# A change to a kernel

A Trainium2 kernel in raw Bass. Each change is traced through the code before it is run; then its result is given, and at the end why.

## The inputs

From the reference program:

~~~python
D_MODEL = 1024
BATCH = 1
SEQ = 2048
DEPTH = 1
N_MIXERS = 4
N_HEADS = 16
HEAD_DIM = D_MODEL // N_HEADS
D_FF = ((8 * D_MODEL // 3 + 127) // 128) * 128
SHORT_CONV_K = 3
CONFORMER_K = 31
FFN_CONV_K = 3
FOX_Q_BLOCK = 128
MOBA_BLOCK = 256
MOBA_TOPK = 3
MOBA_Q_CHUNK = 64
ALIBI_MAX_EXP = 8.0
RMS_EPS = 1e-6
LN_EPS = 1e-5
NEG_INF = -1e30
kernel_name = 'hybrid_interleaved_conv_fox_moba_block'
_drawn_inputs = setup_inputs
def setup_inputs(seed: int = 0) -> dict:
    key = jax.random.key(seed)
    ks = iter(jax.random.split(key, 40))
    f32 = jnp.float32
    D = D_MODEL
    def w(shape, fan_in, mult=1.0):
        return jax.random.normal(next(ks), shape, f32) * (mult * fan_in ** -0.5)
    def gain(shape):
        return 1.0 + 0.02 * jax.random.normal(next(ks), shape, f32)
    def bias(shape):
        return 0.02 * jax.random.normal(next(ks), shape, f32)
    n_a, n_b, n_c, n_d = [len(range(m, DEPTH, N_MIXERS)) for m in range(N_MIXERS)]
    return {
        'x': jax.random.normal(next(ks), (BATCH, SEQ, D), f32),
        'c': jax.random.normal(next(ks), (BATCH, D), f32),
        'ln_mix_g': gain((DEPTH, D)),
        'ln_ffn_g': gain((DEPTH, D)),
        'ada_w': w((DEPTH, D, 6 * D), D, 0.5),
        'ada_b': bias((DEPTH, 6 * D)),
        'ffn_up': w((DEPTH, D, 2 * D_FF), D),
        'ffn_conv': w((DEPTH, FFN_CONV_K, D_FF), FFN_CONV_K),
        'ffn_down': w((DEPTH, D_FF, D), D_FF),
        'sc_in': w((n_a, D, 3 * D), D),
        'sc_conv': w((n_a, SHORT_CONV_K, D), SHORT_CONV_K),
        'sc_out': w((n_a, D, D), D),
        'cf_in': w((n_b, D, 2 * D), D),
        'cf_dw': w((n_b, CONFORMER_K, D), CONFORMER_K),
        'cf_dw_b': bias((n_b, D)),
        'cf_ln_g': gain((n_b, D)),
        'cf_ln_b': bias((n_b, D)),
        'cf_out': w((n_b, D, D), D),
        'fox_in': w((n_c, D, 3 * D + N_HEADS), D),
        'fox_bf': jax.random.uniform(next(ks), (n_c, N_HEADS), f32, 1.0, 4.0),
        'fox_qn': gain((n_c, HEAD_DIM)),
        'fox_kn': gain((n_c, HEAD_DIM)),
        'fox_out': w((n_c, D, D), D),
        'moba_in': w((n_d, D, 3 * D), D),
        'moba_qn': gain((n_d, HEAD_DIM)),
        'moba_kn': gain((n_d, HEAD_DIM)),
        'moba_out': w((n_d, D, D), D),
    }
def setup_inputs(seed=0):
    import zlib
    import numpy as np
    out = dict(_drawn_inputs(seed))
    spreads = {}
    factors = {'ln_mix_g': 4.511, 'ln_ffn_g': 39.138}
    for name, (base, spread) in spreads.items():
        noise = np.random.default_rng([zlib.crc32(name.encode()), seed]).standard_normal(out[name].shape)
        drawn = base * np.exp(spread * noise) if base else spread * noise
        out[name] = jnp.asarray(drawn.astype(out[name].dtype))
    for name, factor in factors.items():
        out[name] = (out[name] * factor).astype(out[name].dtype)
    return out
~~~

## The kernel

This version passes the check below. Parts that the changes do not touch are left out, as marked.

~~~python
from contextlib import ExitStack
import concourse.bass as bass
from concourse import mybir
F32 = mybir.dt.float32
F32R = mybir.dt.float32r
BF16 = mybir.dt.bfloat16
ALU = mybir.AluOpType
ACT = mybir.ActivationFunctionType
P = 128
RMS_EPS = 1e-6
HALVES = 2
BLOCK = 512
KIB = 1024
def decoder_layer(nc, x, c, ln_mix_g, ln_ffn_g, ada_w, ada_b, ffn_up, ffn_conv, ffn_down,
                  sc_in, sc_conv, sc_out, out):
    _, SEQ, D = x.shape
    F = ffn_down.shape[1]
    SPAN = SEQ // HALVES
    NK = D // P
    NF = F // P
    NB = SPAN // BLOCK
    NT = SPAN // P
    TB = BLOCK // P
# ... lines 24 to 30 left out
    UNITS = UB + UC + UP + UE + 2
# ... lines 32 to 48 left out
    ada_v = ada_w[0].rearrange("(k p) n -> k p n", p=P)
    with ExitStack() as ctx:
        arena_base = (nc.sbuf_base + 63) // 64 * 64
        arena_bytes = 204 * KIB
        ctx.enter_context(nc.sbuf_tensor("arena", [P, (arena_bytes + 64) // 4], F32))
        at = [arena_base]
# ... lines 55 to 61 left out
        h_hi = place("h_hi", [P, NB, NK, BLOCK], F32R, region(32 * KIB))
        h_lo_at = region(32 * KIB)
        h_lo = place("h_lo", [P, NB, NK, BLOCK], F32R, h_lo_at)
# ... lines 65 to 69 left out
        Y_at = region(32 * KIB)
# ... lines 71 to 77 left out
        gated = place("gated", [P, 2, BLOCK], F32, YS_at + 2 * (SPAN + 8) * 4)
        m_at = x1_at + 32 * KIB - (SPAN + 8) * 4
        m = place("m", [P, SPAN + 8], F32, m_at)
        ada_sum = place("ada_sum", [P, 2 * D], F32, x1_at + 16 * KIB)
        stage_y = place("stage_y", [P, TB, D], F32, Y_at + 16 * KIB)
# ... lines 83 to 89 stand in the diff
        square_out = place("square_out", [P, D], BF16, scratch_at)
        tmp = place("tmp", [P, BLOCK], F32, scratch_at + 2 * KIB)
        ident = place("ident", [P, P], F32, region(512))
        ones = place("ones", [P, P], F32, region(512))
        vec_rows = place("vec_rows", [P, 2, P], F32, region(1024))
        V_ADA, V_C = 0, 6 * NK
        V_GM, V_GF = V_C + NK, V_C + 2 * NK
        V_SC = V_GF + NK
        ROWS0 = V_SC + TAPS * NK
        V_FC, ROWS1 = ROWS0, TAPS * NF
        cols = place("cols", [P, ROWS0 + ROWS1], F32, region(4 * (ROWS0 + ROWS1)))
        cond = place("cond", [P, NK], F32, region(32))
        scale_c = place("scale_c", [P, 2, NK], F32, region(64))
        shift_c = place("shift_c", [P, 2, NK], F32, region(64))
        mod_tmp = place("mod_tmp", [P, NK], F32, region(32))
# ... lines 105 to 108 left out
        m_halo = place("m_halo", [P, NK, 2], F32, region(NK * 8))
        u_halo = place("u_halo", [P, NF, 2], F32, region(NF * 8))
        ps = ctx.enter_context(nc.psum_tensor("ps", [P, 8, BLOCK], F32))
        def sem(name):
            return ctx.enter_context(nc.semaphore(name))
        vec_loaded, gate_bias_loaded = sem("vec_loaded"), sem("gate_bias_loaded")
        const_made, ident_zeroed = sem("const_made"), sem("ident_zeroed")
        vec_transposed, cols_made, cond_made = sem("vec_transposed"), sem("cols_made"), sem("cond_made")
        ada_loaded = [sem(f"ada_loaded{i}") for i in range(8)]
        ada_used, mod_reduced, mod_made = sem("ada_used"), sem("mod_reduced"), sem("mod_made")
        mod_step = sem("mod_step")
        raw_loaded = [sem(f"raw_loaded{i}") for i in range(2)]
        w_hi_made, w_ready, w_used, gate_folded = sem("w_hi_made"), sem("w_ready"), sem("w_used"), sem("gate_folded")
        load_turns, split_turns = sem("load_turns"), sem("split_turns")
        x_staged = [sem(f"x_staged{i}") for i in range(NT)]
        squared, rstd_made, rstd_step = sem("squared"), sem("rstd_made"), sem("rstd_step")
# ... lines 125 to 130 stand in the diff
        mixer_done, mixer_scaled, x1_made = sem("mixer_done"), sem("mixer_scaled"), sem("x1_made")
        x1_loaded = [sem(f"x1_loaded{i}") for i in range(NB)]
        up_done, u_tapped, ffn_conv_step = sem("up_done"), sem("u_tapped"), sem("ffn_conv_step")
        convolved, silu_made, gated_made = sem("convolved"), sem("silu_made"), sem("gated_made")
# ... lines 135 to 153 stand in the diff
        block = ctx.enter_context(nc.Block())
        @block.sync
# ... lines 156 to 166 stand in the diff
                    sp.wait_ge(w_ready, n - 1)
                    sp.sem_inc(load_turns, 1)
                sp.dma_start(raw[:, r, :] if len(src.shape) == 2 else
                             raw[:, r, :].rearrange("p (a b) -> p a b", a=src.shape[1]),
                             src).then_inc(raw_loaded[r], 16)
            def sc_in_stripe(chunk, j):
                return sc_in_v[:, :, bass.ds(((j + 1) % 3) * D + chunk * P, P)]
            def up_stripe(chunk, j):
                return up_v[:, :, bass.ds(j * F + chunk * P, P)]
            def load_x(h, t):
                if h > 0 and t == 0:
                    sp.wait_ge(up_done, 2 * ITEMS * h)
                if h > 0 and t == TB:
                    sp.wait_ge(down_done, DOWNS * (GROUPS * h - 1))
                sp.dma_start(stage_of(0, t), x_t[NT * h + t]).then_inc(x_staged[t], 16)
# ... lines 182 to 188 left out
            for h in range(HALVES):
                U = UNITS * h
                if h == 0:
                    rows(vec_rows[V_ADA:V_C, 0, :], ada_b[0])
                    rows(vec_rows[V_C:V_GM, 0, :], c[0])
                    rows(vec_rows[V_GM:V_GF, 0, :], ln_mix_g[0])
# ... lines 195 to 208 stand in the diff
                    load_ada(1, range(4, 8))
                    load_raw(1, sc_in_stripe(1, 2), 5)
                    for j in range(6, 9):
                        load_raw(j % 2, sc_in_stripe(j // 3, j % 3), j)
# ... lines 213 to 221 left out
                if h == 0:
                    sp.wait_ge(mod_made, len(VECTORS))
                else:
                    sp.wait_ge(out_stored, 16 * NT * h)
                load_residual(h, 0)
                for i in range(UC):
                    dh, s = divmod(i, NK // 2)
                    load_raw(i % 2, sc_out_v[:, 2 * s:2 * s + 2, dh * BLOCK:(dh + 1) * BLOCK], U + C0 + i)
                    if i == 4:
                        sp.wait_ge(y_made, NK * NB * (h + 1))
# ... lines 232 to 256 left out
        def _(pool):
# ... lines 258 to 265 left out
            def split(n, n2, slot, used, gate=None):
                r, m = n2
                pool.wait_ge(raw_loaded[r], 16 * (m + 1))
                if used is not None:
                    pool.wait_ge(w_used, used)
                if gate is not None:
                    pool.tensor_tensor(raw[:, r, :], raw[:, r, :], gate_row[:, 1, :], ALU.mult).then_inc(gate_folded, 1)
                    pool.wait_ge(gate_folded, gate)
                pool.sem_inc(split_turns, 1)
                pool.tensor_scalar(w_hi[:, slot, :], raw[:, r, :], 1.0, 1.0, ALU.mult, ALU.mult).then_inc(w_hi_made, 1)
                pool.wait_ge(w_hi_made, n + 1)
                pool.tensor_tensor(w_lo[:, slot, :], raw[:, r, :], w_hi[:, slot, :].bitcast(F32),
                                   ALU.subtract).then_inc(w_ready, 1)
            def take_rstd(h, stage, t):
                i = tile_index(h, stage, t)
                pool.wait_ge(squared, i + 1)
                pool.tensor_scalar(mean_sq[:, i:i + 1], sumsq[:, i:i + 1], 1.0 / D, RMS_EPS,
# ... lines 283 to 297 stand in the diff
                split(U + i + extra, (i % 2, (U + i) // 2 + extra_raw), slot_of(i), used, gate)
            for h in range(HALVES):
                U = UNITS * h
# ... lines 301 to 317 stand in the diff
                        split_at(U, i, 6 * pair, 3 * pair)
                for i in range(C0, P0):
                    split_at(U, i)
                take_rstd(h, 1, 0)
# ... lines 322 to 337 left out
                if h == 0:
                    pool.wait_ge(mod_made, len(VECTORS))
# ... lines 340 to 348 left out
        def _(act):
            def square(h, stage, t):
                i = tile_index(h, stage, t)
                if stage == 0:
                    act.wait_ge(x_staged[t], 16 * (h + 1))
                    src = stage_of(stage, t)
                else:
                    act.wait_ge(x1_made, 2 * NT * h + NT + t + 1)
                    src = x1[:, t, :]
                if i > 0:
                    act.wait_ge(squared, i)
                act.activation(square_out[:], src, ACT.Square, accum_out=sumsq[:, i:i + 1]).then_inc(squared, 1)
            def norm(h, stage, t):
                i = tile_index(h, stage, t)
# ... lines 363 to 381 stand in the diff
                    act.activation(y[:, bass.ds(chunk, 1), b * BLOCK:(b + 1) * BLOCK],
                                   m[:, 2 + b * BLOCK:2 + (b + 1) * BLOCK].unsqueeze(1), ACT.Copy,
                                   scale=cols[:, bass.ds(V_SC + 2 * NK + chunk, 1)]).then_inc(m_tapped, 1)
            def make_y_hi(h, n):
                dh, grp, s = n // 8, n // 4 % 2, n % 4
                if n < 2:
                    act.wait_ge(y_made, NB * (NK * h + NK - 1))
                elif n == 3:
                    act.wait_ge(y_made, NB * NK * (h + 1) - 1)
                elif n == 4:
                    act.wait_ge(y_made, NB * NK * (h + 1))
# ... lines 393 to 396 left out
            def ffn_item(h, q, qe, chunk, chunk_e, b, par, j):
# ... lines 398 to 404 left out
                if b == NB - 1 and h + 1 < HALVES:
                    act.activation(u_halo[:, bass.ds(ce, 1), :].rearrange("p a b -> p (a b)"),
                                   ps[:, u_bank, BLOCK - 2:BLOCK], ACT.Copy)
                act.activation(gated[:, pp, :], ps[:, u_bank, :], ACT.Copy,
                               scale=cols[:, bass.ds(V_FC + 2 * NF + ce, 1)]).then_inc(u_tapped, 1)
                act.wait_ge(convolved, Q + 1)
# ... lines 411 to 416 stand in the diff
            act.wait_ge(cols_made, 1)
            act.activation(cond[:], cols[:, V_C:V_GM], ACT.Silu).then_inc(cond_made, 1)
            def norm_block(h, stage, t0):
                square(h, stage, t0)
                for t in range(t0 + 1, t0 + TB):
                    square(h, stage, t)
# ... lines 423 to 428 stand in the diff
            norm_block(0, 0, TB)
# ... lines 430 to 436 stand in the diff
                square(h, 1, 0)
                square(h, 1, 1)
                norm(h, 1, 0)
                make_y_hi(h, 14)
# ... lines 441 to 461 left out
                if h + 1 < HALVES:
# ... lines 463 to 467 left out
                        norm(h + 1, 0, TB + t - 1)
                        square(h + 1, 0, TB + t)
                    norm(h + 1, 0, NT - 1)
                    for t in range(TB, NT):
# ... lines 472 to 489 stand in the diff
                dve.wait_ge(mod_reduced, v + 1)
                if kind == "gate":
                    dve.wait_ge(gate_bias_loaded, 32)
                    dve.tensor_tensor(gate_row[:, which, 0:BLOCK], ps[:, sum_bank(v), :], gate_row[:, which, 0:BLOCK], ALU.add)
                    dve.tensor_tensor(gate_row[:, which, BLOCK:D], ps[:, sum_bank(v) + 1, :], gate_row[:, which, BLOCK:D],
                                      ALU.add).then_inc(mod_made, 1)
# ... lines 496 to 522 stand in the diff
                def yb(b):
                    return y[:, bass.ds(chunk, 1), b * BLOCK:(b + 1) * BLOCK].rearrange("p a n -> p (a n)")
                halo = m_halo[:, bass.ds(chunk, 1), :].rearrange("p a n -> p (a n)")
# ... lines 526 to 532 stand in the diff
                    dve.wait_ge(m_tapped, N + NB * chunk + b + 1)
                    dve.scalar_tensor_tensor(out=yb(b), in0=m[:, 1 + b * BLOCK:1 + (b + 1) * BLOCK], scalar=tap(1),
                                             in1=yb(b), op0=ALU.mult, op1=ALU.add).then_inc(conv_step, 1)
                if h + 1 < HALVES:
                    dve.tensor_copy(halo, m[:, SPAN:SPAN + 2])
                for b in range(NB):
                    dve.wait_ge(conv_step, 2 * N + 2 * NB * chunk + b + 1)
                    dve.scalar_tensor_tensor(out=yb(b), in0=m[:, b * BLOCK:(b + 1) * BLOCK], scalar=tap(0),
                                             in1=yb(b), op0=ALU.mult, op1=ALU.add).then_inc(conv_step, 1)
                if last:
                    make_y_lo(h, 0)
# ... lines 544 to 550 stand in the diff
                dve.wait_ge(y_hi_made, 16 * h + n + 1)
                dve.tensor_tensor(y_lo[:, n % 2], y[:, 2 * s:2 * s + 2, grp * BLOCK:(grp + 1) * BLOCK],
                                  y_hi[:, n % 2].bitcast(F32), ALU.subtract).then_inc(y_split, 1)
            def residual(h, group):
                dh, grp = divmod(group, 2)
                cut = slice(dh * BLOCK, (dh + 1) * BLOCK)
                if h == 0 and group == 0:
                    dve.wait_ge(mod_made, len(VECTORS))
                if dh == 0:
                    dve.wait_ge(x1_loaded[grp], 16 * (h + 1))
                for i in range(TB):
# ... lines 562 to 566 left out
                    dve.tensor_tensor(tmp[:], ps[:, 4 + i, :], gate_row[:, 0, cut], ALU.mult).then_inc(mixer_scaled, 1)
                    dve.wait_ge(mixer_scaled, n + 1)
                    dve.tensor_tensor(x1[:, t, cut], tmp[:], x1[:, t, cut], ALU.add).then_inc(x1_made, 1)
            def ffn_item(h, q, qe, chunk, chunk_e, b, par, j):
# ... lines 571 to 577 left out
                dve.scalar_tensor_tensor(out=g, in0=us[:, j, 1 + b * BLOCK:1 + (b + 1) * BLOCK], scalar=tap(1),
                                         in1=g, op0=ALU.mult, op1=ALU.add).then_inc(ffn_conv_step, 1)
                dve.wait_ge(ffn_conv_step, Q + 1)
                dve.scalar_tensor_tensor(out=g, in0=us[:, j, b * BLOCK:(b + 1) * BLOCK], scalar=tap(0),
                                         in1=g, op0=ALU.mult, op1=ALU.add).then_inc(convolved, 1)
                dve.wait_ge(silu_made, Q + 1)
                dve.wait_ge(up_done, 2 * Q + 2)
                dve.tensor_tensor(g, ps[:, 2 * pp + 1, :], g, ALU.mult).then_inc(gated_made, 1)
                dve.wait_ge(mid_hi_made, Q + 1)
                cut = slice(b * BLOCK, (b + 1) * BLOCK)
                dve.tensor_tensor(mid_lo[par][:, j, cut], g, mid_hi[par][:, j, cut].bitcast(F32),
                                  ALU.subtract).then_inc(mid_ready, 1)
            def add_down(h, g, ge, next_a=False):
                N = DOWNS * (GROUPS * h + g + ge)
                for r in range(DOWNS):
                    t, dh = divmod(r, 2)
                    cut = slice(dh * BLOCK, (dh + 1) * BLOCK)
                    dve.wait_ge(down_done, N + r + 1)
                    dve.tensor_tensor(x1[:, t, cut], ps[:, 4 + r % 4, :], x1[:, t, cut], ALU.add).then_inc(down_added, 1)
                    if next_a and dh == 1 and t in NEXT_A:
                        modulate(h + 1, 0, NEXT_A.index(t))
            dve.sem_inc(down_added, 4)
            dve.wait_ge(const_made, 1)
# ... lines 601 to 609 stand in the diff
            for h in range(HALVES):
                if h == 0:
# ... lines 612 to 618 stand in the diff
                    with dve.Fori(4, NK - 1) as chunk:
                        stage_b(h, chunk)
                else:
                    dve.wait_ge(out_stored, 16 * NT * h)
                    with dve.Fori(0, NK - 1) as chunk:
# ... lines 624 to 650 left out
        def _(pe):
            def products(bank, pairs, start=True, stop=True, gone=(), first_done=None):
                last = len(pairs) - 1
                gone = list(gone)
                for i, ((s_hi, s_lo), (v_hi, v_lo)) in enumerate(pairs):
                    a = pe.matmul(ps[:, bank, :], s_hi, v_hi, start=start and i == 0, stop=False)
                    b = pe.matmul(ps[:, bank, :], s_hi, v_lo, start=False, stop=False)
                    op = pe.matmul(ps[:, bank, :], s_lo, v_hi, start=False, stop=stop and i == last)
                    if i == 0:
                        for done, signal in zip((a, b), gone):
                            done.then_inc(signal, 1)
# ... lines 662 to 690 stand in the diff
                    for i in range(2):
                        op = pe.matmul(ps[:, sum_bank(v) + i, :], ones[:], part[:, i * BLOCK:(i + 1) * BLOCK],
                                       start=True, stop=True)
                else:
                    for k in range(NK):
# ... lines 696 to 701 stand in the diff
                for j in range(3):
                    pe.wait_ge(w_ready, UNITS * h + 3 * chunk + j + 1)
# ... lines 704 to 714 stand in the diff
                slot = slot_of(C0 + 4 * dh + s)
                gone = [y_used] if n > 0 else [w_used]
                if n > 0 and (n - 1) // 4 % 2 == 1:
                    gone.append(w_used)
                if grp == 0:
                    pe.wait_ge(w_ready, UNITS * h + C0 + 4 * dh + s + 1)
                pe.wait_ge(y_split, 16 * h + n + 1)
                for i in range(TB):
                    if s == 0 and n > 0:
                        pe.wait_ge(x1_made, 16 * h + n - TB + i + 1)
                    cut = slice(i * P, (i + 1) * P)
# ... lines 726 to 731 left out
            def up_part(h, q, qe, i, ie, j, b, gone):
                if j == 0 and q >= 2:
                    pe.wait_ge(gated_made, ITEMS * h + q + qe - 1)
                if b == 0:
                    pe.wait_ge(w_ready, UNITS * h + i + ie + 1)
                project(slot_of(i), b, 2 * (q % 2) + j, (w_used,) if gone else ()).then_inc(up_done, 1)
            def down(h, g, ge, i, ie, par, next_a=False):
                N = DOWNS * (GROUPS * h + g + ge)
                slots = slot_of(i), slot_of(i + 1)
                pe.wait_ge(w_ready, UNITS * h + i + ie + 2)
                pe.wait_ge(mid_ready, ITEMS * h + 4 * (g + ge) + 4)
                for r in range(DOWNS):
                    t, dh = divmod(r, 2)
                    cut = slice(t * P, (t + 1) * P)
                    pe.wait_ge(down_added, N + r + 1)
                    products(4 + r % 4, [((mid_hi[par][:, j, cut], mid_lo[par][:, j, cut]),
                                          (w_hi[:, slots[j], dh * BLOCK:(dh + 1) * BLOCK],
                                           w_lo[:, slots[j], dh * BLOCK:(dh + 1) * BLOCK])) for j in range(2)],
                             gone=(w_used,) if r == 0 else (),
                             first_done=w_used if r == DOWNS - 1 else None).then_inc(down_done, 1)
# ... lines 752 to 754 left out
                        transpose_tile(h + 1, 0, NEXT_A.index(t))
            pe.wait_ge(const_made, 1)
            pe.wait_ge(vec_loaded, 16 * 6)
            pe.transpose(ps[:, 2, 0:ROWS0], vec_rows[0:ROWS0, 0, :], ident[0:ROWS0, 0:ROWS0])
# ... lines 759 to 774 stand in the diff
                    with pe.Fori(4, NK) as chunk:
                        stage_b(h, chunk)
                else:
                    stage_b(h, 0, True)
# ... lines 779 to 788 left out
                pe.wait_ge(h_ready, tile_index(h, 1, TB - 1) + 1)
# ... lines 790 to 829 left out
~~~

## The check

Each version is built for the chip and then run in the instruction-level simulator with its race detector on. The run must end, and the outputs must be finite and agree with the reference within bounds. A version can fail by a data race, a semaphore race, a deadlock, NaN or inf, wrong values, a read of memory that it has not written, or a refusal by the build. The simulator fills memory that was never written with NaN and refuses most reads of bytes that still belong to an earlier tile.

## Change 1, to the kernel above

~~~diff
--- before.py
+++ after.py
@@ -83,7 +83,7 @@
         stage_h = place("stage_h", [P, TB, D], F32, h_lo_at + 16 * KIB)
         ada_tile = [place(f"ada_tile{i}", [P, 2 * D], F32, start + (i % 2) * 8 * KIB)
                     for i, start in enumerate((YS_at, YS_at, x1_at, x1_at,
-                                               arena_base, arena_base, arena_base + 16 * KIB, arena_base + 16 * KIB))]
+                                               Y_at, Y_at, arena_base + 16 * KIB, arena_base + 16 * KIB))]
         gate_row = place("gate_row", [P, 2, D], F32, region(8 * KIB))
         scratch_at = region(4 * KIB)
         c_copy = place("c_copy", [P, NB, BLOCK], F32, scratch_at)
@@ -125,6 +125,8 @@
         normed, transposed = sem("normed"), sem("transposed")
         modulated, modulated_act = sem("modulated"), sem("modulated_act")
         h_hi_made, h_ready = sem("h_hi_made"), sem("h_ready")
+        early_transposed, early_modulated = sem("early_transposed"), sem("early_modulated")
+        early_modulated_act, early_hi_made, early_ready = sem("early_modulated_act"), sem("early_hi_made"), sem("early_ready")
         proj_done, c_copied, m_made = sem("proj_done"), sem("c_copied"), sem("m_made")
         m_tapped, conv_step, y_made = sem("m_tapped"), sem("conv_step"), sem("y_made")
         y_hi_made, y_split, y_used = sem("y_hi_made"), sem("y_split"), sem("y_used")
@@ -135,19 +137,28 @@
         mid_hi_made, mid_ready = sem("mid_hi_made"), sem("mid_ready")
         down_done, down_added, out_stored = sem("down_done"), sem("down_added"), sem("out_stored")
         VECTORS = [("shift", 0), ("scale", 0), ("gate", 0), ("shift", 1), ("scale", 1), ("gate", 1)]
-        PAIRS = 3
         def ada_place(p, k):
-            return (k, 1) if p == 0 else (k % 4, 2 * p + k // 4)
+            return (k, None) if p == 0 else (k % 4, 2 * p + k // 4 + 1)
+        def ada_count(p, k):
+            return 2 * NK + NK * (p - 1) + k
+        def half_of_pair(t, f):
+            return t[:, f * D:(f + 1) * D].rearrange("p (v n) -> p v n", v=2)
         def tile_index(h, stage, t):
             return 2 * NT * h + NT * stage + t
         def stage_of(stage, t):
             return (stage_h if t < TB else stage_y)[:, t % TB, :]
-        def banks_of(h, stage, t):
+        def by_halves(h, stage, t):
+            return h == 0 and stage == 0 and t < TB
+        def bank_of(h, stage, t, k):
+            if by_halves(h, stage, t):
+                return t
             if h == 0 and stage == 0:
-                return 2 * (t if t < TB else t % 2)
-            return (4 if stage == 1 and t >= TB else 0) + 2 * (t % 2)
+                return ((2, 3), (1, 5))[t % 2][k // 4]
+            return (4 if stage == 1 and t >= TB else 0) + 2 * (t % 2) + k // 4
+        def proj_count(h, chunk, j, b, first=False):
+            return 2 * 3 * NK * h + 2 * 3 * chunk + (3 * b + j if first else 2 * j + b) + 1
         def sum_bank(v):
-            return 6 + v if v < 2 else 2
+            return 7 if v < 2 else 2
         ITEMS = NF * NB
         DOWNS = 2 * NT
         NEXT_A = (0, 1, 2, 3, 5, 6, 7)
@@ -156,11 +167,15 @@
         def _(sp):
             def rows(dst, src):
                 sp.dma_start(dst, src.rearrange("(r n) -> r n", n=P)).then_inc(vec_loaded, 16)
+            def load_first_ada(f, ks):
+                for k in ks:
+                    src = ada_v[k][:, 0:2 * D].rearrange("p (v n) -> p v n", v=2)
+                    sp.dma_start(half_of_pair(ada_tile[k], f),
+                                 src[:, :, f * BLOCK:(f + 1) * BLOCK]).then_inc(ada_loaded[k], 16)
             def load_ada(p, ks):
                 for k in ks:
                     i, _ = ada_place(p, k)
-                    if p > 0:
-                        sp.wait_ge(ada_used, NK * p + k - 3 if p > 1 or k >= 4 else NK)
+                    sp.wait_ge(ada_used, ada_count(p, k) - 4 + 1)
                     sp.dma_start(ada_tile[i][:], ada_v[k][:, 2 * p * D:2 * (p + 1) * D]).then_inc(ada_loaded[i], 16)
             def load_raw(r, src, n):
                 if not (isinstance(n, int) and n < 2):
@@ -195,14 +210,16 @@
                     rows(vec_rows[V_GF:V_SC, 0, :], ln_ffn_g[0])
                     rows(vec_rows[V_SC:ROWS0, 0, :], sc_conv[0].rearrange("a n -> (a n)"))
                     rows(vec_rows[0:ROWS1, 1, :], ffn_conv[0].rearrange("a n -> (a n)"))
-                    load_ada(0, range(NK))
+                    load_first_ada(0, range(NK - 1))
                     load_raw(0, sc_in_stripe(0, 0), 0)
+                    load_first_ada(0, [NK - 1])
+                    load_raw(1, sc_in_stripe(0, 1), 1)
+                    load_first_ada(1, range(NK))
                     for t in range(TB, NT):
                         load_x(h, t)
-                    load_raw(1, sc_in_stripe(0, 1), 1)
+                    load_raw(0, sc_in_stripe(0, 2), 2)
                     for i, v in enumerate((2, 5)):
                         sp.dma_start(gate_row[:, i, :], ada_b[:, v * D:(v + 1) * D].broadcast_to([P, D])).then_inc(gate_bias_loaded, 16)
-                    load_raw(0, sc_in_stripe(0, 2), 2)
                     load_ada(1, range(4))
                     load_raw(1, sc_in_stripe(1, 0), 3)
                     load_raw(0, sc_in_stripe(1, 1), 4)
@@ -283,15 +300,20 @@
                                    ALU.mult, ALU.add).then_inc(rstd_step, 1)
                 pool.wait_ge(rstd_step, i + 1)
                 pool.tensor_tensor(rstd[:, i:i + 1], mean_sq[:, i:i + 1], minus_half[:], ALU.pow).then_inc(rstd_made, 1)
-            def make_h_lo(h, stage, t):
+            def make_h_lo(h, stage, t, early=False):
                 i = tile_index(h, stage, t)
                 b, tt = divmod(t, TB)
                 cut = slice(tt * P, tt * P + P)
-                pool.wait_ge(h_hi_made, i + 1)
+                ks = range(NK)
+                if by_halves(h, stage, t):
+                    ks = range(NK // 2) if early else range(NK // 2, NK)
+                pool.wait_ge(early_hi_made if early else h_hi_made, i + 1)
                 if t >= TB:
                     pool.wait_ge(h_ready, i)
-                pool.tensor_tensor(h_lo[:, b, :, cut], stage_of(stage, t).rearrange("p (k n) -> p k n", k=NK),
-                                   h_hi[:, b, :, cut].bitcast(F32), ALU.subtract).then_inc(h_ready, 1)
+                ks = slice(ks[0], ks[-1] + 1)
+                pool.tensor_tensor(h_lo[:, b, ks, cut], stage_of(stage, t).rearrange("p (k n) -> p k n", k=NK)[:, ks],
+                                   h_hi[:, b, ks, cut].bitcast(F32), ALU.subtract
+                                   ).then_inc(early_ready if early else h_ready, 1)
             def split_at(U, i, extra=0, extra_raw=0, gate=None):
                 o = occupant_of(i)
                 used = None if U + o < 0 else U + o + 1 + extra
@@ -301,17 +323,21 @@
                 for t in range(TB):
                     take_rstd(h, 0, t)
                 split_at(U, 0)
+                if h == 0:
+                    for t in range(TB):
+                        make_h_lo(h, 0, t, early=True)
                 split_at(U, 1)
-                if h == 0:
-                    for t in range(TB, NT):
-                        take_rstd(h, 0, t)
                 for t in range(TB):
                     make_h_lo(h, 0, t)
                     if h > 0:
                         take_rstd(h, 0, TB + t)
+                if h == 0:
+                    for t in range(TB, NT):
+                        take_rstd(h, 0, t)
+                    split_at(U, 2)
                 for t in range(TB, NT):
                     make_h_lo(h, 0, t)
-                for i in range(2, 6):
+                for i in range(3 if h == 0 else 2, 6):
                     split_at(U, i)
                 with pool.Fori(0, NK // 2 - 1) as pair:
                     for i in range(6, 12):
@@ -363,19 +389,21 @@
                 act.wait_ge(rstd_made, i + 1)
                 src = stage_of(stage, t) if stage == 0 else x1[:, t, :]
                 act.activation(stage_of(stage, t), src, ACT.Copy, scale=rstd[:, i:i + 1]).then_inc(normed, 1)
-            def modulate(h, stage, t):
+            def modulate(h, stage, t, early=False):
                 i = tile_index(h, stage, t)
-                bank = banks_of(h, stage, t)
+                ks = range(NK // 2, NK)
+                if by_halves(h, stage, t):
+                    ks = range(2, 4) if early else range(6, 8)
                 dst = stage_of(stage, t)
-                act.wait_ge(transposed, i + 1)
-                for k in range(NK // 2, NK):
-                    op = act.activation(dst[:, k * P:(k + 1) * P], ps[:, bank + 1, (k % 4) * P:(k % 4 + 1) * P],
+                act.wait_ge(early_transposed if early else transposed, i + 1)
+                for k in ks:
+                    op = act.activation(dst[:, k * P:(k + 1) * P], ps[:, bank_of(h, stage, t, k), (k % 4) * P:(k % 4 + 1) * P],
                                         ACT.Identity, scale=scale_c[:, stage, k:k + 1], bias=shift_c[:, stage, k:k + 1])
-                op.then_inc(modulated_act, 1)
-            def stage_b(h, chunk):
+                op.then_inc(early_modulated_act if early else modulated_act, 1)
+            def stage_b(h, chunk, first=False):
                 N = NB * NK * h
                 for b in range(NB):
-                    act.wait_ge(proj_done, 6 * NK * h + 6 * chunk + b + 1)
+                    act.wait_ge(proj_done, proj_count(h, chunk, 0, b, first))
                     act.activation(c_copy[:, b, :], ps[:, 4 + b, :], ACT.Copy).then_inc(c_copied, 1)
                 for b in range(NB):
                     act.wait_ge(m_made, N + NB * chunk + b + 1)
@@ -411,6 +439,7 @@
                 act.activation(gated[:, pp, :], gated[:, pp, :], ACT.Silu).then_inc(silu_made, 1)
                 act.wait_ge(gated_made, Q + 1)
                 act.activation(mid_hi[par][:, j, b * BLOCK:(b + 1) * BLOCK], gated[:, pp, :], ACT.Copy).then_inc(mid_hi_made, 1)
+            act.wait_ge(vec_loaded, 16 * 6)
             for t in range(TB):
                 act.dma_start(stage_of(0, t), x_t[t]).then_inc(x_staged[t], 16)
             act.wait_ge(const_made, 1)
@@ -423,6 +452,9 @@
                     norm(h, stage, t - 1)
                 norm(h, stage, t0 + TB - 1)
             norm_block(0, 0, 0)
+            act.wait_ge(mod_made, 1)
+            for t in range(TB):
+                modulate(0, 0, t, early=True)
             act.wait_ge(mod_made, 2)
             for t in range(TB):
                 modulate(0, 0, t)
@@ -430,7 +462,9 @@
             for t in range(TB, NT):
                 modulate(0, 0, t)
             for h in range(HALVES):
-                with act.Fori(0, NK) as chunk:
+                if h == 0:
+                    stage_b(h, 0, first=True)
+                with act.Fori(1 if h == 0 else 0, NK) as chunk:
                     stage_b(h, chunk)
                 for n in range(14):
                     make_y_hi(h, n)
@@ -472,18 +506,33 @@
                         modulate(h + 1, 0, t)
         @block.vector
         def _(dve):
+            def add_product(ada_sum, tile, k, n):
+                if k == 0:
+                    dve.tensor_scalar(ada_sum, tile, cond[:, k:k + 1], None, ALU.mult).then_inc(ada_used, 1)
+                else:
+                    dve.wait_ge(ada_used, n)
+                    dve.scalar_tensor_tensor(out=ada_sum, in0=tile, scalar=cond[:, k:k + 1], in1=ada_sum,
+                                             op0=ALU.mult, op1=ALU.add).then_inc(ada_used, 1)
+            def first_ada_products(f, ks):
+                for k in ks:
+                    dve.wait_ge(ada_loaded[k], 16 * (f + 1))
+                    add_product(ada_sum[:, f * D:(f + 1) * D], ada_tile[k][:, f * D:(f + 1) * D], k, NK * f + k)
             def ada_products(p, ks):
                 for k in ks:
                     i, m = ada_place(p, k)
                     dve.wait_ge(ada_loaded[i], 16 * m)
                     if k == 0:
-                        if p > 0:
-                            dve.wait_ge(mod_reduced, 2 * p)
-                        dve.tensor_scalar(ada_sum[:], ada_tile[i][:], cond[:, k:k + 1], None, ALU.mult).then_inc(ada_used, 1)
-                    else:
-                        dve.wait_ge(ada_used, NK * p + k)
-                        dve.scalar_tensor_tensor(out=ada_sum[:], in0=ada_tile[i][:], scalar=cond[:, k:k + 1],
-                                                 in1=ada_sum[:], op0=ALU.mult, op1=ALU.add).then_inc(ada_used, 1)
+                        dve.wait_ge(mod_reduced, 2 * p)
+                    add_product(ada_sum[:], ada_tile[i][:], k, ada_count(p, k))
+            def first_mod_vectors(f):
+                ks = slice(f * NK // 2, (f + 1) * NK // 2)
+                shift, scale = (ps[:, sum_bank(0), (2 * f + v) * 4:(2 * f + v + 1) * 4] for v in range(2))
+                dve.wait_ge(mod_reduced, f + 1)
+                dve.tensor_tensor(shift_c[:, 0, ks], shift, cols[:, V_ADA:V_ADA + NK][:, ks], ALU.add)
+                dve.tensor_tensor(mod_tmp[:, ks], scale, cols[:, V_ADA + NK:V_ADA + 2 * NK][:, ks], ALU.add).then_inc(mod_step, 1)
+                dve.wait_ge(mod_step, f + 1)
+                dve.scalar_tensor_tensor(out=scale_c[:, 0, ks], in0=mod_tmp[:, ks], scalar=1.0,
+                                         in1=cols[:, V_GM:V_GF][:, ks], op0=ALU.add, op1=ALU.mult).then_inc(mod_made, 1)
             def mod_vector(v):
                 kind, which = VECTORS[v]
                 bias = cols[:, V_ADA + v * NK:V_ADA + (v + 1) * NK]
@@ -496,27 +545,31 @@
                 elif kind == "shift":
                     dve.tensor_tensor(shift_c[:, which, :], ps[:, sum_bank(v), 0:NK], bias, ALU.add).then_inc(mod_made, 1)
                 else:
-                    gain = cols[:, V_GF:V_SC] if which else cols[:, V_GM:V_GF]
                     dve.tensor_tensor(mod_tmp[:], ps[:, sum_bank(v), 0:NK], bias, ALU.add).then_inc(mod_step, 1)
-                    dve.wait_ge(mod_step, which + 1)
-                    dve.scalar_tensor_tensor(out=scale_c[:, which, :], in0=mod_tmp[:], scalar=1.0, in1=gain,
-                                             op0=ALU.add, op1=ALU.mult).then_inc(mod_made, 1)
-            def modulate(h, stage, t):
+                    dve.wait_ge(mod_step, 3)
+                    dve.scalar_tensor_tensor(out=scale_c[:, which, :], in0=mod_tmp[:], scalar=1.0,
+                                             in1=cols[:, V_GF:V_SC], op0=ALU.add, op1=ALU.mult).then_inc(mod_made, 1)
+            def modulate(h, stage, t, early=False):
                 i = tile_index(h, stage, t)
-                bank = banks_of(h, stage, t)
+                ks, made = range(NK // 2), range(NK)
+                if by_halves(h, stage, t):
+                    ks, made = (range(0, 2), range(0, 4)) if early else (range(4, 6), range(4, 8))
                 dst = stage_of(stage, t)
-                dve.wait_ge(transposed, i + 1)
-                for k in range(NK // 2):
+                done = early_modulated if early else modulated
+                dve.wait_ge(early_transposed if early else transposed, i + 1)
+                for k in ks:
                     op = dve.tensor_scalar(dst[:, k * P:(k + 1) * P],
-                                           ps[:, bank + k // 4, (k % 4) * P:(k % 4 + 1) * P],
+                                           ps[:, bank_of(h, stage, t, k), (k % 4) * P:(k % 4 + 1) * P],
                                            scale_c[:, stage, k:k + 1], shift_c[:, stage, k:k + 1], ALU.mult, ALU.add)
-                op.then_inc(modulated, 1)
+                op.then_inc(done, 1)
                 b, tt = divmod(t, TB)
-                dve.wait_ge(modulated, i + 1)
-                dve.wait_ge(modulated_act, i + 1)
-                dve.tensor_copy(h_hi[:, b, :, tt * P:tt * P + P],
-                                dst.rearrange("p (k n) -> p k n", k=NK)).then_inc(h_hi_made, 1)
-            def stage_b(h, chunk, last=False):
+                dve.wait_ge(done, i + 1)
+                dve.wait_ge(early_modulated_act if early else modulated_act, i + 1)
+                made = slice(made[0], made[-1] + 1)
+                dve.tensor_copy(h_hi[:, b, made, tt * P:tt * P + P],
+                                dst.rearrange("p (k n) -> p k n", k=NK)[:, made]
+                                ).then_inc(early_hi_made if early else h_hi_made, 1)
+            def stage_b(h, chunk, first=False, last=False):
                 N = NB * NK * h
                 def tap(w):
                     return cols[:, bass.ds(V_SC + w * NK + chunk, 1)]
@@ -526,7 +579,7 @@
                 dve.tensor_copy(m[:, 0:2], halo)
                 for b in range(NB):
                     dve.wait_ge(c_copied, N + NB * chunk + b + 1)
-                    dve.wait_ge(proj_done, 6 * NK * h + 6 * chunk + NB + b + 1)
+                    dve.wait_ge(proj_done, proj_count(h, chunk, 1, b, first))
                     dve.tensor_tensor(m[:, 2 + b * BLOCK:2 + (b + 1) * BLOCK], ps[:, 6 + b, :], c_copy[:, b, :],
                                       ALU.mult).then_inc(m_made, 1)
                 for b in range(NB):
@@ -544,7 +597,7 @@
                     make_y_lo(h, 1)
                 for b in range(NB):
                     dve.wait_ge(conv_step, 2 * N + 2 * NB * chunk + NB + b + 1)
-                    dve.wait_ge(proj_done, 6 * NK * h + 6 * chunk + 2 * NB + b + 1)
+                    dve.wait_ge(proj_done, proj_count(h, chunk, 2, b, first))
                     dve.tensor_tensor(yb(b), ps[:, b, :], yb(b), ALU.mult).then_inc(y_made, 1)
             def make_y_lo(h, n):
                 grp, s = n // 4 % 2, n % 4
@@ -601,9 +654,14 @@
             dve.wait_ge(vec_transposed, 1)
             dve.tensor_copy(cols[:], ps[:, 2, 0:ROWS0 + ROWS1]).then_inc(cols_made, 1)
             dve.wait_ge(cond_made, 1)
-            ada_products(0, range(NK))
-            mod_vector(0)
-            mod_vector(1)
+            first_ada_products(0, range(NK))
+            first_ada_products(1, range(NK - TB))
+            first_mod_vectors(0)
+            dve.wait_ge(mod_made, 1)
+            for t in range(TB):
+                modulate(0, 0, t, early=True)
+                first_ada_products(1, [NK - TB + t])
+            first_mod_vectors(1)
             dve.wait_ge(mod_made, 2)
             for t in range(NT):
                 modulate(0, 0, t)
@@ -612,7 +670,7 @@
                     for chunk in range(4):
                         p, part = 1 + chunk // 2, chunk % 2
                         ada_products(p, range(4 * part, 4 * part + 4))
-                        stage_b(h, chunk)
+                        stage_b(h, chunk, first=chunk == 0)
                         if part == 1:
                             mod_vector(2 * p)
                             mod_vector(2 * p + 1)
@@ -662,29 +720,42 @@
                         if first_done is not None:
                             op.then_inc(first_done, 1)
                 return op
-            def project(slot, b, bank, gone=()):
+            def project(slot, b, bank, gone=(), ks=range(NK)):
                 return products(bank, [((w_hi[:, slot, k * P:(k + 1) * P], w_lo[:, slot, k * P:(k + 1) * P]),
-                                        (h_hi[:, b, k, :], h_lo[:, b, k, :])) for k in range(NK)], gone=gone)
-            def transpose_tile(h, stage, t):
+                                        (h_hi[:, b, k, :], h_lo[:, b, k, :])) for k in ks],
+                                ks[0] == 0, ks[-1] == NK - 1, gone=gone)
+            def transpose_tile(h, stage, t, early=False):
                 i = tile_index(h, stage, t)
-                bank = banks_of(h, stage, t)
                 src = stage_of(stage, t)
                 pe.wait_ge(normed, i + 1)
-                if h == 0 and stage == 0 and t == 3:
-                    pe.wait_ge(mod_made, 2)
+                ks = range(NK)
+                if by_halves(h, stage, t):
+                    ks = range(NK // 2) if early else range(NK // 2, NK)
+                    if not early:
+                        pe.wait_ge(early_modulated, t + 1)
+                        pe.wait_ge(early_modulated_act, t + 1)
                 if stage == 1 and t == TB:
                     pe.wait_ge(x1_made, 16 * h + 16)
-                before = [u for u in range(t) if banks_of(h, stage, u) == bank]
+                before = [u for u in range(t) if bank_of(h, stage, u, 0) == bank_of(h, stage, t, 0)]
                 if before:
-                    pe.wait_ge(modulated, tile_index(h, stage, before[-1]) + 1)
-                    pe.wait_ge(modulated_act, tile_index(h, stage, before[-1]) + 1)
-                for k in range(NK):
-                    op = pe.transpose(ps[:, bank + k // 4, (k % 4) * P:(k % 4 + 1) * P],
+                    n = max(before[-1], TB - 1) if h == 0 and stage == 0 else before[-1]
+                    pe.wait_ge(modulated, tile_index(h, stage, n) + 1)
+                    pe.wait_ge(modulated_act, tile_index(h, stage, n) + 1)
+                for k in ks:
+                    op = pe.transpose(ps[:, bank_of(h, stage, t, k), (k % 4) * P:(k % 4 + 1) * P],
                                       src[:, k * P:(k + 1) * P], ident[:])
-                op.then_inc(transposed, 1)
+                op.then_inc(early_transposed if early else transposed, 1)
+            def first_reduce_mod(f):
+                pe.wait_ge(ada_used, NK * (f + 1))
+                for v in range(2):
+                    for k in range(NK // 2):
+                        at = (2 * f + v) * 4 + k
+                        op = pe.matmul(ps[:, sum_bank(0), at:at + 1], ada_sum[:, f * D:(f + 1) * D][:, v * BLOCK + k * P:v * BLOCK + (k + 1) * P],
+                                       ones[:, 0:1], start=True, stop=True)
+                op.then_inc(mod_reduced, 1)
             def reduce_mod(v):
                 part = ada_sum[:, v % 2 * D:(v % 2 + 1) * D]
-                pe.wait_ge(ada_used, NK * (v // 2 + 1))
+                pe.wait_ge(ada_used, ada_count(v // 2, NK))
                 if v > 2:
                     pe.wait_ge(mod_made, v)
                 if VECTORS[v][0] == "gate":
@@ -696,6 +767,26 @@
                         op = pe.matmul(ps[:, sum_bank(v), k:k + 1], part[:, k * P:(k + 1) * P], ones[:, 0:1],
                                        start=True, stop=True)
                 op.then_inc(mod_reduced, 1)
+            def first_chunk():
+                early, late = range(NK // 2), range(NK // 2, NK)
+                banks = (4, 6, 0)
+                pe.wait_ge(early_ready, TB)
+                for j in range(2):
+                    pe.wait_ge(w_ready, j + 1)
+                    project(j, 0, banks[j], ks=early)
+                first_reduce_mod(1)
+                for t in range(TB):
+                    transpose_tile(0, 0, t)
+                pe.wait_ge(h_ready, TB)
+                for j in range(2):
+                    project(j, 0, banks[j], ks=late).then_inc(proj_done, 1)
+                for t in range(TB, NT):
+                    transpose_tile(0, 0, t)
+                pe.wait_ge(w_ready, 3)
+                project(2, 0, banks[2]).then_inc(proj_done, 1)
+                pe.wait_ge(h_ready, NT)
+                for j in range(3):
+                    project(j, 1, banks[j] + 1, (w_used,) if j > 0 else ()).then_inc(proj_done, 1)
             def stage_b(h, chunk, first=False):
                 N = NB * NK * h
                 free = (c_copied, m_made, y_made)
@@ -704,11 +795,11 @@
                     for b in range(NB):
                         if first and j == 0:
                             pe.wait_ge(h_ready, tile_index(h, 0, TB * b + TB - 1) + 1)
-                            if h > 0 and b == 0:
+                            if b == 0:
                                 pe.wait_ge(down_added, DOWNS * GROUPS * h + 4)
                         if not first:
                             pe.wait_ge(free[j], N + NB * (chunk - 1) + b + 1)
-                        gone = (w_used,) if b == 0 and not (first and j == 0 and h == 0) else ()
+                        gone = (w_used,) if b == 0 else ()
                         project(j, b, (4, 6, 0)[j] + b, gone).then_inc(proj_done, 1)
             def mixer_step(h, n):
                 dh, grp, s = n // 8, n // 4 % 2, n % 4
@@ -759,16 +850,15 @@
             pe.transpose(ps[:, 2, ROWS0:ROWS0 + ROWS1], vec_rows[0:ROWS1, 1, :], ident[0:ROWS1, 0:ROWS1]
                          ).then_inc(vec_transposed, 1)
             pe.wait_ge(cols_made, 1)
-            for t in range(3):
-                transpose_tile(0, 0, t)
-            reduce_mod(0)
-            reduce_mod(1)
-            for t in range(3, NT):
-                transpose_tile(0, 0, t)
+            for t in range(TB):
+                transpose_tile(0, 0, t, early=True)
+            first_reduce_mod(0)
             for h in range(HALVES):
                 if h == 0:
+                    first_chunk()
                     for chunk in range(4):
-                        stage_b(h, chunk, chunk == 0)
+                        if chunk > 0:
+                            stage_b(h, chunk)
                         if chunk % 2 == 1:
                             reduce_mod(chunk + 1)
                             reduce_mod(chunk + 2)
~~~

### Trace

1. Hunks in order.
- ada tiles 4 and 5 move from arena_base to Y_at.
- Five early semaphores are added.
- Helpers change: `ada_place`, `ada_count`, `bank_of`, `proj_count`, and `sum_bank` gives 7 for v<2.
- SP loads the first ada pair in two halves, reorders `load_raw`, and changes the `load_ada` wait.
- Pool gains early `make_h_lo` and moves split 2.
- ACT gains early `modulate`, `first` in stage_b, and a `vec_loaded` wait before the x loads.
- DVE gains half products, `first_mod_vectors` and early modulate.
- PE gains `ks` in project, half transposes, `first_reduce_mod` and `first_chunk`; the w_used condition is simplified.

2. Placement. h_hi is 2·8·512·4 = 32 KiB, so block 0 takes the first 16 KiB. Early modulate writes h_hi block 0 while tiles 4..7 are still live. Tiles 4 and 5 are now at Y_at 0..16 KiB, and tiles 6 and 7 at arena_base+16 KiB, which is block 1. Block 1 is first written by DVE at t=4, after `dve.wait_ge(mod_made, 2)`, which needs all 16 products. stage_y starts at Y_at+16 KiB, clear of both tiles. y chunk 0 is written only after m_made. No overlap remains.

3. Half layout. `half_of_pair` puts 512 shift columns and 512 scale columns in columns f·1024 onward, and the source slice takes columns f·512 of each vector. Reduction writes bank 7 columns (2f+v)·4+k, and `first_mod_vectors` reads the same four for ks 4f..4f+3. The values match. mod_step reaches 1, 2, then 3 for vector 4, as `wait_ge(mod_step, 3)` asks. mod_made reaches 2 before vector 2.

4. Ada counts. Pair 1, k=0: SP waits for ada_used 16-3 = 13, and tile 0's second half was consumed at 9. For k=4 the wait is 17, exactly the use of tile 0 by pair 1. Pair 2, k=0 waits for 21, the use by k=4. `ada_place(1,0)` gives m=3, that is 48, which is 16+16+16. The totals are right.

5. Are the intermediate values of ada_loaded unambiguous? SP issues `load_first_ada(0, range(NK - 1))`, `load_raw` with n = 0, `load_first_ada(0, [NK - 1])`, `load_raw` with n = 1, then `load_first_ada(1, range(NK))`. `load_raw` skips its waits where `n < 2`, and `load_first_ada` has none. Tile 0 therefore has two DMAs in flight, each ending in `.then_inc(ada_loaded[k], 16)`. DVE's first trip is `dve.wait_ge(ada_loaded[k], 16 * (f + 1))` with f=0, thus 16. The old version let a second load of a tile begin only after ada_used had shown the first consumed; that wait is gone for this second load.

6. Could the queue close that? The Trainium skill's DMA page, on why a DMA increments by 16, says up to 16 engines finish independently and that two in-flight DMAs sharing one semaphore can fill each other's count. It also says completion is not FIFO per issuing engine. So 16 can consist of increments from both half loads while part of half 0 is missing. DVE reads half 0 straight after the wait. The `vec_loaded` and `gate_bias_loaded` waits ask only for the full total, and raw_loaded reuse is gated by w_ready. This one is open for all eight tiles: the wait of 16 can be met by different increments.

7. PSUM reads in early modulate. `bank_of` returns t for t<4 at any k. DVE reads bank t, columns of k=0,1, and ACT reads bank t, columns of k=2,3. Both wait only for early_transposed (t+1) and mod_made 1. The same happens late with k=4,5 and 6,7. Formerly ACT read `bank + 1`. The PSUM page of the Trainium skill counts two engines reading one bank and quadrant at once as a collision, disjoint columns included. Nothing orders the two readers. This is a second fault, if the detector counts two reads; it is met later than the ada_loaded wait.

8. Transposes. The late half of t overwrites bank t only after `early_modulated` and `early_modulated_act` reach t+1, and reads stage columns k=4..7 that early modulate leaves alone. For t=4, banks 2 and 3: before=[2], n=max(2,3)=3, so modulated 4 covers both. t=5 uses banks 1 and 5 with n=3. t=6 waits for index 4, and t=7 for index 5. Bank 2's earlier vector transposes are closed by `pe.wait_ge(cols_made, 1)`.

9. Accumulation. Early project in banks 4 and 6 starts with start=True and keeps the group open. The writes in between go to banks 7 and 0..3, so no bits of 4 or 6 are cleared. The late call has start False and stop True. Bank 5, a transposition target at t=5 and 7, is reused only after h_ready 8. Bank 7's second reduction needs ada_used 16, which DVE issues after its read of half 0; project into bank 7 follows h_ready 8.

10. Counts in the first chunk. proj_done goes 1,2,3 for block 0 and 4,5,6 for block 1, equal to 3b+j+1. w_used rises at j=1 and j=2 of block 1, two increments as before, each after the previous slot's last matmul. Chunk 1 raises it at j=0 for slot 2. The ordinary formula gives 7 for chunk 1, j=0, b=0, matching.

11. Cycle check. Early transposes need normed only. mod_reduced 1 needs ada_used 8. DVE does 12 products, then early tiles, then products 13..16. Pool does split 0, early h_lo, split 1, late h_lo, the rstds, split 2. Split 2's raw load waits for w_ready 1. PE needs early_ready 4 and w_ready 2, then ada_used 16. SP blocks at 13 only after the raw load 2. ACT's new wait needs six unguarded row loads. No cycle shows.

12. h_lo block 1 overlies stage_h. Pool writes it at t=4 after h_ready 4, which follows every early and late reader of stage_h. DVE's `stage_b(h, chunk, first=False, last=False)` changes positional order, and the call for the last chunk is left out, so its form cannot be checked.

13. Weighing. Arithmetic, banks, placement and progress hold. Two faults remain: the ada_loaded wait of 16 with two in-flight DMAs on one semaphore, present on every schedule and met at DVE's first product, and the shared bank read by DVE and ACT, met later. The forecast is a semaphore race on ada_loaded, with the bank conflict as second choice.

Verdict before the run: it fails with a semaphore race (chance of passing: 30 in 100).

### Result

The version failed with a semaphore race.

~~~text
SemaphoreRace: DVE (I-2601) waits for semaphore $107 ada_loaded0 >= 16, which can be met by SP (I-103) (incremented it to 16) and also by SP (I-113) (incremented it to 32): on hardware the wait may pass after either.
~~~

## Trying a fix

Steps 5 and 6 found this. For tile 0, I-103 is the half 0 load, credited with 16, and I-113 the half 1 load, credited with 32. Both increment `ada_loaded0`, so I-2601 cannot tell them apart at 16. All eight tiles need a separate semaphore for half 1.

~~~diff
--- before.py
+++ after.py
@@ -116,4 +116,5 @@
         vec_transposed, cols_made, cond_made = sem("vec_transposed"), sem("cols_made"), sem("cond_made")
         ada_loaded = [sem(f"ada_loaded{i}") for i in range(8)]
+        ada_half_loaded = [sem(f"ada_half_loaded{i}") for i in range(8)]
         ada_used, mod_reduced, mod_made = sem("ada_used"), sem("mod_reduced"), sem("mod_made")
         mod_step = sem("mod_step")
@@ -139,5 +140,5 @@
         VECTORS = [("shift", 0), ("scale", 0), ("gate", 0), ("shift", 1), ("scale", 1), ("gate", 1)]
         def ada_place(p, k):
-            return (k, None) if p == 0 else (k % 4, 2 * p + k // 4 + 1)
+            return (k, None) if p == 0 else (k % 4, 2 * p + k // 4)
         def ada_count(p, k):
             return 2 * NK + NK * (p - 1) + k
@@ -172,5 +173,5 @@
                     src = ada_v[k][:, 0:2 * D].rearrange("p (v n) -> p v n", v=2)
                     sp.dma_start(half_of_pair(ada_tile[k], f),
-                                 src[:, :, f * BLOCK:(f + 1) * BLOCK]).then_inc(ada_loaded[k], 16)
+                                 src[:, :, f * BLOCK:(f + 1) * BLOCK]).then_inc((ada_loaded, ada_half_loaded)[f][k], 16)
             def load_ada(p, ks):
                 for k in ks:
@@ -516,5 +517,5 @@
             def first_ada_products(f, ks):
                 for k in ks:
-                    dve.wait_ge(ada_loaded[k], 16 * (f + 1))
+                    dve.wait_ge((ada_loaded, ada_half_loaded)[f][k], 16)
                     add_product(ada_sum[:, f * D:(f + 1) * D], ada_tile[k][:, f * D:(f + 1) * D], k, NK * f + k)
             def ada_products(p, ks):
~~~

Each half's wait of 16 is now met only by its own DMA, for all eight tiles. `ada_loaded[0]` next rises after `ada_used` 13, behind DVE's first wait, and `ada_place` counts 32, 48, 64 and 80 for pairs 1 and 2. Eight more semaphores should fit. The main risk is a hidden second fault: step 7's shared PSUM bank read by DVE and ACT, which may be reported if the detector counts two reads, or the left-out last `stage_b` call of DVE. Chance of passing: 77 in 100.

The patched version failed with a data race.

~~~text
PsumBankConflict: PSUM bank conflict (core 0): DVE READ(ps) and the earlier Activation READ(ps) both use PSUM bank 0, partitions 0-31, and nothing orders them: the earlier instruction is Activation instruction #14 and engine DVE is only synchronized with Activation instructions through #13. Two engines may not access one 2048-byte PSUM bank within the same 32-partition quadrant at the same time, reads included and whether or not their bytes overlap (here partitions 0-127 on Activation and 0-127 on DVE): the bank is one single-ported RAM per partition and the hardware does not arbitrate. On trn2 the NEFF runs to completion and NRT reports TRAINIUM_NC_ERROR_TYPE_PSUM_COLLISION (NRT_EXEC_COMPLETED_WITH_ERR, code 1004), a colliding read can return corrupted data and a colliding Activation or DVE write is mostly dropped; measured for every pairing of a PE write, an Activation read or write and a DVE read or write in one block, clean across quadrants and across banks. Order the two with a semaphore wait, or put them on different banks. (neuron-cc's scheduler fences such pairs, in a pass co
~~~

### A second try, on top of the first

The `ada_loaded` race is gone; the fault it hid is the one step 7 named. DVE and ACT both read PSUM bank 0, and DVE has synchronized with Activation only through #13, one short of #14. The message is cut after its remedies. For tiles 0 to 3 of half 0, `bank_of` returns `t` for every k. ACT takes k 2 and 3 (later 6 and 7) where DVE takes 0 and 1 (later 4 and 5), both released by the same transpose count. Formerly ACT read `bank + 1`. All four tiles, early and late, need an order. With sums in bank 7 and open groups in banks 4 and 6, separate banks would need a new packing of tiles. DVE raises `early_modulated` or `modulated` before it waits for ACT, so an ACT wait on that count suffices. Later tiles give the engines different banks.

~~~diff
--- before.py
+++ after.py
@@ -398,4 +398,6 @@
                 dst = stage_of(stage, t)
                 act.wait_ge(early_transposed if early else transposed, i + 1)
+                if by_halves(h, stage, t):
+                    act.wait_ge(early_modulated if early else modulated, i + 1)
                 for k in ks:
                     op = act.activation(dst[:, k * P:(k + 1) * P], ps[:, bank_of(h, stage, t, k), (k % 4) * P:(k % 4 + 1) * P],
~~~

ACT's read of bank t now follows DVE's, and PE rewrites the bank only after both early counts reach t+1. DVE increments its count before waiting for `modulated_act` or its early twin, so no cycle forms, and both counts rise on DVE alone. Banks 2 and 3 for tile 4 and banks 1 and 5 for tile 5 are taken after count 4 of both engines. What remains is a further hidden fault, such as the left-out last `stage_b` call of DVE. Chance of passing: 84 in 100.

The patched version passed the check.

The last run confirms both mends together: the version passed the check, though it was not run on a chip. The patch cures the bank conflict by a real order, giving up the overlap of DVE's and ACT's bank reads within each of tiles 0 to 3. Giving each tile's reads to one engine was another place to mend. Both forecasts' worry over DVE's last `stage_b` call was a guess at left-out lines; no fault showed there.

## Why change 1 failed

The rule for the loads is in the first message and in the Trainium skill's DMA page: up to 16 engines finish independently, and two DMAs in flight on one semaphore let a wait pass early. Before the change, the second load of tile 0 first waited for `ada_used` 8, so the first had been consumed. A chip could be harmed: DVE could read a half tile not fully landed; that page reports such stale reads measured on trn2.

The rule for the second fault is in the second message: two engines may not read one bank in the same quadrant at once, even in disjoint columns. Before the change, `bank + 1` for ACT against `bank + k // 4` with k below 4 for DVE kept the two in different banks. A chip could report an error and return wrong values.

The trace in hindsight. The forecast was right. Steps 5 and 6 decided it, with the reported semaphore and value.

Step 7 holds too: the checker does count two reads, and it reported the shared bank once the load race was gone. The failing version held both faults, and the patched version passes with both mended.

Step 11 is false in "then early tiles, then products 13..16": the loop puts one product after each early tile, so 13 follows tile 0 and 16 follows tile 3. Its "Early transposes need normed only" omits `pe.wait_ge(cols_made, 1)` ahead of them on PE. Neither makes a cycle.

The pass of the patched version showed no fault in placement or counts, though no run tested those hunks alone. Step 12 rested partly on a left-out call.

To carry over. When two DMAs increment one semaphore, as the halves of a split load may, check whether the second can be issued before the wait on the first has passed. If so, if the issuing engine has not itself waited for the first, and if that wait asks for less than the total of both, give each DMA its own semaphore or hold the second back until the wait has passed. When tiles are packed into fewer PSUM banks, check also that no two engines are left reading or writing one bank in the same quadrant with nothing to order them.
